# A change to a kernel

A Trainium2 kernel in raw Bass. Each change is traced through the code before it is run; then its result is given, and at the end why.

## The inputs

From the reference program:

~~~python
D_MODEL = 1024
BATCH = 1
SEQ = 2048
DEPTH = 1
DEC_BATCH = 1
DEC_SEQ = 32
PAST_LEN = 512
CHUNK = 64
MIX_WIDTH = D_MODEL
POOL_WIDTH = MIX_WIDTH // 2
POOL_WINDOWS = (2, 4, 8, 16)
POOL_GROUPS = len(POOL_WINDOWS)
POOL_GROUP_WIDTH = POOL_WIDTH // POOL_GROUPS
POOL_HIST = max(POOL_WINDOWS) - 1
SB_WIDTH = MIX_WIDTH - POOL_WIDTH
SB_HEAD_DIM = 64
SB_HEADS = SB_WIDTH // SB_HEAD_DIM
SB_SCALE = 1.0 / math.sqrt(SB_HEAD_DIM)
QBLOCK = 128
D_FF = int(math.ceil(8 * D_MODEL / 3 / 256)) * 256
DEEPNORM_ALPHA = (2 * DEPTH) ** 0.25
DEEPNORM_BETA = (8 * DEPTH) ** -0.25
LN_EPS = 1e-5
kernel_name = "pool_stickbreak_hybrid_stream_step"
_drawn_inputs = setup_inputs
def setup_inputs(seed: int = 0) -> dict:
    key = jax.random.key(seed)
    kk = jax.random.split(key, 20)
    f32 = jnp.float32
    nrm = lambda k, shape: jax.random.normal(k, shape, f32)
    v_col = jnp.concatenate([jnp.ones((POOL_WIDTH + 2 * SB_WIDTH,), f32),
                             jnp.full((SB_WIDTH,), DEEPNORM_BETA, f32)])
    return {
        "x_prompt": nrm(kk[0], (BATCH, SEQ, D_MODEL)),
        "x_sample": nrm(kk[1], (DEC_BATCH, DEC_SEQ, D_MODEL)),
        "cache_k": nrm(kk[2], (DEPTH, DEC_BATCH, PAST_LEN, SB_HEADS, SB_HEAD_DIM)),
        "cache_v": DEEPNORM_BETA * nrm(kk[3], (DEPTH, DEC_BATCH, PAST_LEN, SB_HEADS, SB_HEAD_DIM)),
        "state_pool": nrm(kk[4], (DEPTH, DEC_BATCH, POOL_HIST, POOL_WIDTH)),
        "c_prompt": nrm(kk[5], (BATCH, D_MODEL)),
        "c_sample": nrm(kk[6], (DEC_BATCH, D_MODEL)),
        "w_ada": 0.5 * D_MODEL ** -0.5 * nrm(kk[7], (DEPTH, D_MODEL, 6 * D_MODEL)),
        "b_ada": 0.02 * nrm(kk[8], (DEPTH, 6 * D_MODEL)),
        "w_in": D_MODEL ** -0.5 * nrm(kk[9], (DEPTH, D_MODEL, POOL_WIDTH + 3 * SB_WIDTH)) * v_col,
        "w_pool": POOL_GROUP_WIDTH ** -0.5 * nrm(kk[10], (DEPTH, POOL_GROUPS, POOL_GROUP_WIDTH, POOL_GROUP_WIDTH)),
        "pool_scale": 1.0 + 0.1 * nrm(kk[11], (DEPTH, POOL_WIDTH)),
        "w_o": DEEPNORM_BETA * MIX_WIDTH ** -0.5 * nrm(kk[12], (DEPTH, MIX_WIDTH, D_MODEL)),
        "ln1_g": 1.0 + 0.02 * nrm(kk[13], (DEPTH, D_MODEL)),
        "ln1_b": 0.02 * nrm(kk[14], (DEPTH, D_MODEL)),
        "w_gu": D_MODEL ** -0.5 * nrm(kk[15], (DEPTH, D_MODEL, 2 * D_FF)),
        "w_down": DEEPNORM_BETA * D_FF ** -0.5 * nrm(kk[16], (DEPTH, D_FF, D_MODEL)),
        "ln2_g": 1.0 + 0.02 * nrm(kk[17], (DEPTH, D_MODEL)),
        "ln2_b": 0.02 * nrm(kk[18], (DEPTH, D_MODEL)),
    }
def setup_inputs(seed=0):
    import zlib
    import numpy as np
    out = dict(_drawn_inputs(seed))
    spreads = {}
    factors = {'cache_k': 8.0,
     'cache_v': 7.297,
     'state_pool': 4.718,
     'pool_scale': 5.304,
     'ln1_g': 20.531,
     'ln1_b': 21.55,
     'ln2_g': 23.292,
     'ln2_b': 23.719,
     'w_gu': 3.612,
     'w_down': 3.615}
    for name, (base, spread) in spreads.items():
        noise = np.random.default_rng([zlib.crc32(name.encode()), seed]).standard_normal(out[name].shape)
        drawn = base * np.exp(spread * noise) if base else spread * noise
        out[name] = __import__('jax').numpy.asarray(drawn.astype(out[name].dtype))
    for name, factor in factors.items():
        out[name] = (out[name] * factor).astype(out[name].dtype)
    return out
~~~

## The kernel

This version passes the check below. Parts that the changes do not touch are left out, as marked.

~~~python
import concourse.bass as bass
from concourse import mybir
from contextlib import ExitStack
f32 = mybir.dt.float32
f16 = mybir.dt.float16
bf16 = mybir.dt.bfloat16
i32 = mybir.dt.int32
ALU = mybir.AluOpType
ACT = mybir.ActivationFunctionType
AX = mybir.AxisListType
RMAX = bass.bass_isa.ReduceOp.max
P = 128
D = 1024
KD = D // P
SEQ = 2048
NT = SEQ // P
TS = 32
# ... lines 18 to 21 left out
SBW = 512
HD = 64
NH = SBW // HD
# ... lines 25 to 27 left out
BLK = 512
# ... lines 29 to 31 left out
TOP = 14
# ... lines 33 to 35 left out
def encoder_step(nc, x_prompt, x_sample, cache_k, cache_v, state_pool, c_prompt, c_sample,
# ... lines 37 to 41 left out
    with ctx:
        def sb(name, shape, dt):
            return ctx.enter_context(nc.sbuf_tensor(name, shape, dt))
        def sem(name):
            return ctx.enter_context(nc.semaphore(name))
# ... lines 47 to 52 left out
        ident = sb("ident", [P, P], f32)
        ident_b = sb("ident_b", [P, P], bf16)
# ... lines 55 to 58 left out
        small = sb("small", [P, 112], f32)
        wmax = sb("wmax", [P, 40], f32)
        ones_r = sb("ones_r", [8, P], f32)
        hidden_t = sb("hidden_t", [P, NT + 1, KD, 2, P], f16)
        WORK = 33000
        work = sb("work", [P, WORK], f32)
        ps = ctx.enter_context(nc.psum_tensor("ps", [P, 8, 512], f32))
        def w32(at, n):
            assert at + n <= WORK, (at, n)
            return work[:, at:at + n]
        def w16(at, n):
            assert at + n // 2 <= WORK, (at, n)
            return work[:, at:at + n // 2].bitcast(f16)
        C_NEGHALF, C_SH, C_FH, C_SH2, C_FH2 = 0, 1, 2, 3, 4
        C_SGU, C_SWD, C_SWO, C_SMIX = 5, 6, 7, 8
        C_FGU, C_FWD, C_FWO, C_FMIX, C_SHID, C_FHID = 9, 10, 11, 12, 13, 14
        C_F1, C_F2, C_FWOMIX, C_FDOWN = 15, 16, 17, 18
        C_W = 20
        C_EPS = 19
        C_PSCALE = 24
# ... lines 79 to 81 left out
        C_TS, C_TF = 64, 72
        C_ZNOW = 61
        C_SPARE = 63
        C_Z = 80
        C_INV = 46
        def c1(i, n=1):
            return col[:, i:i + n]
        A_X = [w32(1024 * i, 1024) for i in range(6)] + [w32(22528, 1024), w32(23552, 1024)]
        A_WADA = w32(6144, 16384).rearrange("p (s k n) -> p s k n", s=8, k=KD)
        A_FULL = w32(24576, 4096).rearrange("p (q k n) -> p q k n", q=4, k=2)
        A_HISTROW = w32(28672, 512)
        A_CROW = w32(29184, 128)
        A_BROW = w32(29312, 128)
        A_CSIG = w32(29440, 16)
# ... lines 96 to 102 stand in the diff
        B_U = w32(10240, UW)
        B_S = [w32(12352, UW), w32(14464, UW)]
        B_THL = [w16(23360 + 2048 * s, 4096).rearrange("p (h t) -> p h t", h=2) for s in range(2)]
        B_VT = [w32(12352, TOK), w32(14464, TOK)]
# ... lines 107 to 112 left out
        C_Q = [w16(3072 * e, 2048) for e in range(2)]
        C_K = [w16(3072 * e + 1024, 4096).rearrange("p (h t) -> p h t", h=2) for e in range(2)]
        PRP = 2052
        C_PR = w32(6144, 4 * PRP)
# ... lines 117 to 125 stand in the diff
        C_KS = w32(23728, 128).rearrange("p (h t) -> p h t", h=4)
        C_VN = w32(23856, 512)
        C_SST = w32(24368, 128)
# ... lines 129 to 134 left out
        C_TRI = work[:, 32560:32816].bitcast(bf16)
        MOD_ROW = w32(32304, 256)
# ... lines 137 to 164 left out
        ct_mm, csig_set, ct_set = sem("ct_mm"), sem("csig_set"), sem("ct_set")
        ada_mm, ada_row, mod_turned = sem("ada_mm"), sem("ada_row"), sem("mod_turned")
# ... lines 167 to 184 left out
        vmax_set, mix_max, mix_ar, mix_set = sem("vmax_set"), sem("mix_max"), sem("mix_ar"), sem("mix_set")
        wm_in = [sem("wm_in0"), sem("wm_in1")]
        wm_done = sem("wm_done")
# ... lines 188 to 194 stand in the diff
                                                    sem("scan_set"), sem("prod_set"))
        at_mm, at_act, at_dve, av_mm = sem("at_mm"), sem("at_act"), sem("at_dve"), sem("av_mm")
        o_scaled, o_split, tri_set = sem("o_scaled"), sem("o_split"), sem("tri_set")
# ... lines 198 to 216 left out
        class Steps:
            def __init__(self, eng, sem_):
                self.eng, self.sem, self.n, self.reg, self.lo, self.per = eng, sem_, 0, None, 0, 0
            def done(self, ins):
                ins.then_inc(self.sem, 1)
                self.n += 1
# ... lines 223 to 234 left out
        def moving(k, hl, blk):
            if blk < 4:
                return hidden_t[:, 4 * blk:4 * blk + 4, k, hl, :]
            return hidden_t[:, NT, k, hl, 0:TS]
# ... lines 239 to 242 left out
        UNITS = [(b, kc) for b in range(4) for kc in range(b, -1, -1)]
        NU = len(UNITS)
        NTILE = 4 * NU * NH
        def tile_of(m):
            u, j = m // 4, m % 4
            b, kc = UNITS[u % NU]
            return u, u // NU, b, kc, j, (j + 1) * P if kc == b else BLK
# ... lines 250 to 255 stand in the diff
        ADA_AT = [NU * h + u for h in range(6) for u in (0, 3, 6)][1:17]
        FIN_TURN, FIN_SPREAD = 4 * (6 * NU + 1) + 1, 4 * (6 * NU + 3) + 1
        TOP_COL, TOP_DIAG = small[:, 16:17], small[:, 17:22]
# ... lines 259 to 289 left out
        nv_p = new_v_prompt[0, 0].rearrange("(i p) h d -> i p (h d)", p=P)
# ... lines 291 to 302 left out
        def _(sp):
# ... lines 304 to 306 left out
            def load_ada(s):
                sp.dma_start(A_WADA[:, s, :, :], w_ada_k[:, :, 256 * s:256 * (s + 1)]).then_inc(wada_in[s // 2], 16)
# ... lines 309 to 378 left out
            def load_qk(hp, e):
                r = slice(HD * e, HD * e + HD)
                for half in range(2):
                    rows = slice(HD * half, HD * half + HD)
                    sp.dma_start(C_Q[e][rows, :], q_hl_dram[hp, half, r, :]).then_inc(head_in[e], 16)
# ... lines 384 to 390 stand in the diff
                prompt, sample = (nk_p, nk_s) if c < 4 else (nv_p, nv_s)
                at = slice((c % 4) * P, (c % 4 + 1) * P)
                sp.wait_ge(kvt_out, m + 1)
# ... lines 394 to 451 left out
            def load_ada_piece(i):
                if i:
                    sp.wait_ge(z_mm, 4 * ADA_AT[i - 1] + 1)
                sp.dma_start(C_ADA, w_ada_k[:, :, 2 * D + 256 * i:2 * D + 256 * (i + 1)]).then_inc(ada_in, 16)
            w_o_k = w_o[0].rearrange("(k p) n -> k p n", p=P)
            load_ada_piece(0)
            load_pool(0)
            for h in range(NH):
                for i in range(16):
# ... lines 461 to 470 stand in the diff
                            load_ada_piece(i)
                if h % 2 == 0 and h < NH - 2:
                    load_pool(h // 2 + 1)
                if h == 6:
                    sp.wait_ge(pool_lo, 20)
# ... lines 476 to 482 stand in the diff
                        sp.dma_start(D_RAW[k], w_o_k[k]).then_inc(wo_raw, 16)
            sp.wait_ge(scan_set, NTILE)
            sp.wait_ge(prod_set, NTILE)
            sp.wait_ge(at_mm, NTILE)
# ... lines 487 to 491 left out
            sp.wait_ge(av_mm, NTILE)
# ... lines 493 to 566 left out
        def _(pool):
# ... lines 568 to 600 left out
            for c in range(1, 16):
                s = c % 2
                pool.wait_ge(w_mx, c + 1)
                all_max(small[:, 8 + s:9 + s], small[:, 6 + s:7 + s]).then_inc(w_ar, 1)
            pool.memset(c1(C_SPARE), 0.0)
            def product(m):
                u, h, b, kc, j, w = tile_of(m)
# ... lines 608 to 618 left out
            def head_split(blk, issued):
# ... lines 620 to 625 left out
                pool.wait_ge(o_scaled, blk + 1)
                own.done(pool.tensor_copy(dst[0], st))
                own.wait()
                pool.tensor_tensor(dst[1], st, dst[0], ALU.subtract).then_inc(o_split, 1)
# ... lines 630 to 638 left out
            def rstd_d(ready, done, n, s):
                pool.wait_ge(ready, n)
                rstd(D_STAT[s]).then_inc(done, 1)
            def lo_d(t, s, rows=P):
                pool.wait_ge(d_hi, t + 1)
                pool.tensor_tensor(hidden_t[:, t, :, 1, 0:rows], D_HF[s].rearrange("p (k t) -> p k t", k=KD)[:, :, 0:rows],
                                   hidden_t[:, t, :, 0, 0:rows], ALU.subtract).then_inc(d_lo, 1)
# ... lines 646 to 652 left out
            def lo_hid(grp, j, blk):
                cols, n = blk_cols(grp, blk), blk_width(grp, blk)
                pool.wait_ge(hid_hi, hid_n(grp, j, blk))
                pool.tensor_tensor(E_HID[:, j, 1, cols:cols + n], E_H[:, 0:n], E_HID[:, j, 0, cols:cols + n],
                                   ALU.subtract).then_inc(hid_lo, 1)
# ... lines 658 to 671 left out
        def _(act):
            act.wait_ge(ct_mm, 1)
            act.activation(A_CSIG, ps[:, 6, 0:16], ACT.Sigmoid).then_inc(csig_set, 1)
            def modulate(src_bank, full, t, s, vec, group, done, rows=P):
                for k in range(KD):
                    ins = act.activation(full[:, k * P:k * P + rows],
                                         ps[:, src_bank + k // 4, (k % 4) * P:(k % 4) * P + rows], ACT.Identity,
                                         scale=mod_t[:, vec + 1, k, group:group + 1],
                                         bias=mod_t[:, vec, k, group:group + 1])
                ins.then_inc(done, 1)
            def hi_part(t, full, full_done, hi_done, rows=P):
                act.wait_ge(full_done, t + 1)
                act.activation(hidden_t[:, t, :, 0, 0:rows], full.rearrange("p (k t) -> p k t", k=KD)[:, :, 0:rows],
                               ACT.Identity).then_inc(hi_done, 1)
            def full_a(g, k):
# ... lines 687 to 690 left out
                act.activation(A_FULL[:, k // 2, k % 2, :], ps[:, 4 + k % 4, :], ACT.Identity,
                               scale=mod_t[:, 1, k, 0:1], bias=mod_t[:, 0, k, 0:1]).then_inc(a_full, 1)
            def high_a(g, q):
                act.wait_ge(a_full, 8 * g + 2 * q + 2)
                act.activation(hidden_t[:, 4 * g:4 * g + 4, 2 * q:2 * q + 2, 0, :].rearrange("p i k t -> p k i t"),
                               A_FULL[:, q, :, :].rearrange("p k (i t) -> p k i t", t=P),
                               ACT.Identity).then_inc(a_hi, 1)
# ... lines 698 to 704 left out
            def sample_a():
                act.wait_ge(a_tr, 33)
                for k in range(KD):
                    ins = act.activation(A_SFULL[:, k, :], ps[:, 4, TS * k:TS * (k + 1)], ACT.Identity,
                                         scale=mod_t[:, 1, k, 1:2], bias=mod_t[:, 0, k, 1:2])
                ins.then_inc(a_full, 1)
                act.wait_ge(a_full, 33)
                act.activation(hidden_t[:, NT, :, 0, 0:TS], A_SFULL, ACT.Identity).then_inc(a_hi, 1)
            act.wait_ge(mod_set, 1)
            def w_split(c, s):
                act.wait_ge(w_s, c + 1)
                act.activation(B_HL[s][:, 0:KD * P], B_RAW[s], ACT.Identity,
                               scale=c1(C_W + 2 * s)).then_inc(w_hi, 1)
            def evac(c, s, dst, prompt_at=0, sample_at=SEQ):
                for blk in range(5):
# ... lines 720 to 722 left out
                    act.activation(dst[:, at:at + n], ps[:, blk, 0:n], ACT.Identity,
                                   scale=c1(C_W + 2 * s + 1)).then_inc(proj_out, 1)
            def wpool_evac(g):
                for blk in range(5):
# ... lines 727 to 729 left out
                    act.activation(B_S[g % 2][:, BLK * blk:BLK * blk + n], ps[:, 5 + m % 2, 0:n], ACT.Identity,
                                   scale=c1(C_PSCALE + g)).then_inc(wpool_out, 1)
# ... lines 732 to 745 left out
            def high_part(c, src):
                act.wait_ge(proj_out, 5 * c + 4)
                act.activation(B_THL[c % 2][:, 0, :], src[:, 0:SEQ], ACT.Identity,
                               scale=c1(C_TS + c - 4)).then_inc(t_hi, 1)
# ... lines 750 to 757 left out
            def evac_rows(c, s, blk):
                act.wait_ge(proj_mm, 5 * c + blk + 1)
                at, n = (BLK * blk, BLK) if blk < 4 else (SEQ, TS)
                act.activation(B_VT[s][:, at:at + n], ps[:, blk, 0:n], ACT.Identity,
                               scale=c1(C_W + 2 * s + 1)).then_inc(proj_out, 1)
            def rows_out(m):
# ... lines 764 to 767 left out
                act.activation(B_STG[m % 4][0:rows, 0:n], ps[0:rows, 5 + m % 2, 0:n], ACT.Identity).then_inc(kvt_out, 1)
# ... lines 769 to 799 left out
            def plus(m):
                u, h, b, kc, j, w = tile_of(m)
                n, z = pair_width(m), m % 4
                act.wait_ge(z_mm, m + 2)
                if u >= 3:
                    act.wait_ge(at_mm, 4 * u - 8)
# ... lines 806 to 808 left out
                act.activation(C_A[u % 3][:, j:j + 2, 0:n], ps[:, z:z + 2, 0:n], ACT.Sigmoid,
                               scale=c1(C_Z + 2 * (h // 2) + 1)).then_inc(be_set, 1)
                if j == 0 and u in ADA_AT:
# ... lines 812 to 844 stand in the diff
                    src = C_POOL[:, BLK * q:BLK * (q + 1)].rearrange("p (i t) -> p i t", t=P)
                    dst = hidden_t[:, 4 * q:4 * q + 4, g, 0, :]
                else:
                    src, dst = C_POOL[:, SEQ:TOK], hidden_t[:, NT, g, 0, 0:TS]
                act.activation(dst, src, ACT.Identity, scale=c1(C_SMIX)).then_inc(pool_hi, 1)
            def wo_high(k):
# ... lines 851 to 854 left out
                act.activation(D_WO[k][:, 0, :], D_RAW[k], ACT.Identity, scale=c1(C_SWO)).then_inc(wo_hi, 1)
# ... lines 856 to 860 left out
            blk = 0
            for m in range(NTILE + 9):
                if m % 2 == 0 and m + 2 < NTILE:
# ... lines 864 to 884 stand in the diff
                act.wait_ge(sz_mm, g + 1)
                for dst, sc in ((C_SP[g], -SCALE), (C_SA[g], SCALE)):
                    act.activation(dst[:, 0:PAST], ps[:, 6, 0:PAST], ACT.Sigmoid, scale=sc).then_inc(ssig, 1)
                    act.activation(dst[:, PAST:PAST + TS], ps[:, 7, 0:TS], ACT.Sigmoid, scale=sc).then_inc(ssig, 1)
# ... lines 889 to 894 left out
            def gu_split(n, s, used):
# ... lines 896 to 898 left out
                act.activation(E_GHL[s][:, 0, :, :, :], E_GRAW, ACT.Identity, scale=c1(C_SGU)).then_inc(gu_hi, 1)
            def hidden(grp, j, blk):
# ... lines 901 to 906 left out
                act.activation(E_SIG[:, 0:n], ps[:, 2 * blk, 0:n], ACT.Sigmoid, scale=c1(C_F1)).then_inc(sig_set, 1)
                act.wait_ge(hid_set, m)
                act.activation(E_HID[:, j, 0, cols:cols + n], E_H[:, 0:n], ACT.Identity).then_inc(hid_hi, 1)
# ... lines 910 to 914 left out
            def dn_split(g):
                act.wait_ge(wd_raw[g % 3], 16 * (g // 3 + 1))
                act.activation(E_DHL[slab_home(g)][:, 0, :], E_DRAW[g % 3], ACT.Identity,
                               scale=c1(C_SWD)).then_inc(wd_hi, 1)
                if g and g + 2 < 6 * NF and g % (2 * NF) not in (2 * NF - 2, 2 * NF - 1):
                    load_dn(g + 2)
            def gate_rows(b):
                act.wait_ge(g2_mm, b + 1)
                act.activation(E_G2[:, b, :], ps[:, 4 + 2 * b:6 + 2 * b, :].rearrange("p a n -> p (a n)"),
                               ACT.Identity).then_inc(g2_set, 1)
# ... lines 925 to 966 left out
        def _(v):
# ... lines 968 to 980 left out
            def stats(x, stat, rows, aggr):
                own.done(v.bn_stats(stat[0:rows, 0:6], x[0:rows, 0:512]))
                step(v.bn_stats(stat[0:rows, 6:12], x[0:rows, 512:1024]))
                v.memset(small[:, 64:65], 0.0)
# ... lines 985 to 988 left out
            def xhat_a(t, rows=P):
                x, stat = A_X[t % 8][0:rows, :], A_STAT[t % 8][0:rows, :]
                v.wait_ge(a_rstd, t + 1)
                v.tensor_scalar(x, x, stat[:, 12:13], stat[:, 15:16], ALU.subtract, ALU.mult).then_inc(a_xhat, 1)
            def low_a(g, q):
                v.wait_ge(a_hi, 4 * g + q + 1)
                hi, lo = [hidden_t[:, 4 * g:4 * g + 4, 2 * q:2 * q + 2, half, :].rearrange("p i k t -> p k i t")
# ... lines 996 to 1006 stand in the diff
            own.wait()
            v.memset(small[:, 64:65], 0.0).then_inc(ct_set, 1)
            def mod_scale(vec, top, s_col, f_col, bound):
                flat = [mod_t[:, vec + i, :, :].rearrange("p k b -> p (k b)") for i in range(2)]
                step(v.tensor_tensor(small[:, 4:5], top[:, 0:1], top[:, 1:2], ALU.add))
                step(v.tensor_scalar(c1(bound), small[:, 4:5], LN_ROOT, None, ALU.mult))
                pow2(c1(bound), c1(s_col), c1(f_col))
                own.done(v.tensor_scalar(flat[0], flat[0], c1(s_col), None, ALU.mult))
                return v.tensor_scalar(flat[1], flat[1], c1(s_col), None, ALU.mult)
            def mod_maxima(vec, dst):
                flat = [mod_t[:, vec + i, :, :].rearrange("p k b -> p (k b)") for i in range(2)]
                step(v.tensor_scalar(flat[1], flat[1], 1.0, None, ALU.add))
                own.done(abs_max(dst[:, 0:1], flat[0]))
# ... lines 1020 to 1026 stand in the diff
            ada_rows(0)
            stats_a(0)
            stats_a(1)
            ada_rows(1)
# ... lines 1031 to 1043 left out
            mod_maxima(0, small[:, 0:2]).then_inc(mod_max, 1)
# ... lines 1045 to 1048 left out
            mod_scale(0, small[:, 2:4], C_SH, C_FH, C_BOUND).then_inc(mod_set, 1)
            def prep_max(c):
# ... lines 1051 to 1054 left out
                abs_max(small[:, 6 + s:7 + s], B_RAW[s]).then_inc(w_mx, 1)
# ... lines 1056 to 1072 left out
            def prep_low(c):
                s = c % 2
                v.wait_ge(w_hi, c + 1)
                v.scalar_tensor_tensor(B_HL[s][:, KD * P:2 * KD * P], B_RAW[s], c1(C_W + 2 * s),
                                       B_HL[s][:, 0:KD * P], ALU.mult, ALU.subtract).then_inc(w_lo, 1)
            def pool_rows(g):
# ... lines 1079 to 1094 left out
                v.tensor_tensor(dst[:, 16:first], dst[:, 16:first], B_U[:, 16:first],
                                ALU.subtract).then_inc(pooled_set, 1)
# ... lines 1097 to 1103 left out
            def low_part(c, src):
                v.wait_ge(t_hi, c - 3)
                v.scalar_tensor_tensor(B_THL[c % 2][:, 1, :], src[:, 0:SEQ], c1(C_TS + c - 4), B_THL[c % 2][:, 0, :],
                                       ALU.mult, ALU.subtract).then_inc(t_lo, 1)
# ... lines 1108 to 1120 left out
            v.tensor_copy(small[:, 8:9], ps[:, 3, 4:5]).then_inc(w_ar, 1)
# ... lines 1122 to 1139 left out
            v.tensor_tensor(hidden_t[:, NT, :, 1, 0:TS], A_SFULL, hidden_t[:, NT, :, 0, 0:TS],
                            ALU.subtract).then_inc(a_lo, 1)
# ... lines 1142 to 1181 left out
            v.memset(small[:, 64:65], 0.0).then_inc(mix_max, 1)
            v.memset(small[:, 65:66], 0.0).then_inc(vmax_set, 1)
# ... lines 1184 to 1186 left out
            def mix_scale():
# ... lines 1188 to 1190 left out
                v.memset(small[:, 64:65], 0.0).then_inc(mix_set, 1)
            def scan(m):
                u, h, b, kc, j, w = tile_of(m)
                at = BLK * kc
# ... lines 1195 to 1199 left out
                if kc == b:
                    v.tensor_tensor_scan(row, ps[:, m % 4, w - 1::-1], C_TRI[:, 4 * P - 1:4 * P - w - 1 if j < 3 else None:-1],
                                         1.0, ALU.mult, ALU.max).then_inc(scan_set, 1)
# ... lines 1203 to 1213 stand in the diff
                                             ALU.add))
                if k == FIN_TURN:
# ... lines 1216 to 1236 stand in the diff
                    src = C_POOL[:, BLK * q:BLK * (q + 1)].rearrange("p (i t) -> p i t", t=P)
                    hi, lo = [hidden_t[:, 4 * q:4 * q + 4, g, half, :] for half in range(2)]
                else:
                    src = C_POOL[:, SEQ:TOK]
                    hi, lo = [hidden_t[:, NT, g, half, 0:TS] for half in range(2)]
                v.scalar_tensor_tensor(lo, src, c1(C_SMIX), hi, ALU.mult, ALU.subtract).then_inc(pool_lo, 1)
            def wo_low(k):
                v.wait_ge(wo_hi, k + 1)
                v.scalar_tensor_tensor(D_WO[k][:, 1, :], D_RAW[k], c1(C_SWO), D_WO[k][:, 0, :],
                                       ALU.mult, ALU.subtract).then_inc(wo_lo, 1)
            def fin_maxima():
                top = small[:, 86:91]
# ... lines 1249 to 1258 left out
            def fin_products():
# ... lines 1260 to 1263 left out
                own.done(v.tensor_tensor(c1(C_FDOWN), c1(C_FWD), c1(C_FHID), ALU.mult))
                step(v.tensor_tensor(c1(C_F1), c1(C_FGU), c1(C_FH2), ALU.mult))
                own.done(v.tensor_tensor(c1(C_F2), c1(C_F1), c1(C_SHID), ALU.mult))
# ... lines 1267 to 1270 left out
            for m in range(NTILE + 10):
                if m < NTILE:
                    scan(m)
                if m == 0:
# ... lines 1275 to 1292 stand in the diff
                    wo_low(m - NTILE + 2)
                if m == 224:
                    fin_maxima()
# ... lines 1296 to 1300 left out
            def keys_turned(hp):
                v.wait_ge(ck_mm, hp + 1)
                v.tensor_copy(C_CKT[:, hp, :], ps[:, 6 + hp % 2, :]).then_inc(ck_set, 1)
# ... lines 1304 to 1314 left out
            def sample_out():
# ... lines 1316 to 1319 left out
                v.tensor_tensor(hidden_t[:, NT, 4:8, 1, 0:TS], st, hidden_t[:, NT, 4:8, 0, 0:TS],
                                ALU.subtract).then_inc(so_split, 1)
# ... lines 1322 to 1328 left out
            def front_d(t):
# ... lines 1330 to 1336 left out
                v.scalar_tensor_tensor(D_R[s][r, :], D_X[s][r, :], ALPHA, D_R[s][r, :],
                                       ALU.mult, ALU.add).then_inc(d_res, 1)
                v.wait_ge(d_res, t + 1)
                stats(D_R[s], D_STAT[s], rows, d_aggr1)
            def xhat_d(t):
# ... lines 1342 to 1345 left out
                v.tensor_scalar(D_XH[s][r, :], D_X1[s][r, :], D_STAT[s][r, 12:13], D_STAT[s][r, 15:16],
                                ALU.subtract, ALU.mult).then_inc(d_xhat, 1)
            def back_d(t):
# ... lines 1349 to 1358 left out
                v.scalar_tensor_tensor(D_X1[s][r, :], D_R[s][r, :], stat[r, 15:16], D_LN1[1][r, :],
                                       ALU.mult, ALU.add).then_inc(d_x1, 1)
                v.wait_ge(d_x1, t + 1)
                stats(D_X1[s], stat, rows, d_aggr2)
            def gu_low(n, s):
                v.wait_ge(gu_hi, n + 1)
                v.scalar_tensor_tensor(E_GHL[s][:, 1, :, :, :].rearrange("p k w n -> p (k w n)"),
                                       E_GRAW.rearrange("p k w n -> p (k w n)"), c1(C_SGU),
                                       E_GHL[s][:, 0, :, :, :].rearrange("p k w n -> p (k w n)"),
                                       ALU.mult, ALU.subtract).then_inc(gu_lo, 1)
# ... lines 1369 to 1400 left out
            def dn_low(g):
                v.wait_ge(wd_hi, g + 1)
                home = E_DHL[slab_home(g)]
                v.scalar_tensor_tensor(home[:, 1, :], E_DRAW[g % 3], c1(C_SWD), home[:, 0, :],
                                       ALU.mult, ALU.subtract).then_inc(wd_lo, 1)
# ... lines 1406 to 1408 left out
            def summed(n):
# ... lines 1410 to 1418 left out
                v.scalar_tensor_tensor(E_X1[n % 3][r, :], E_X1[n % 3][r, :], ALPHA, E_TMP[r, :],
                                       ALU.mult, ALU.add).then_inc(e_res, 1)
# ... lines 1421 to 1424 left out
            def normed(n):
# ... lines 1426 to 1429 left out
                v.scalar_tensor_tensor(x, x, stat[:, 15:16], ln2_rows[r, 1, :],
                                       ALU.mult, ALU.add).then_inc(e_y, 1)
# ... lines 1432 to 1467 left out
        def _(pe):
            pe.wait_ge(consts_set, 1)
            pe.wait_ge(cond_in, 48)
            pe.transpose(ps[:, 6, 0:16], A_CROW[0:16, :], ident[0:16, 0:16]).then_inc(ct_mm, 1)
            pe.transpose(ps[:, 7, 64:112], A_BROW[0:48, :], ident[0:48, 0:48]).then_inc(ct_mm, 1)
            def turn_a(g, k):
# ... lines 1474 to 1477 left out
                for i in range(4):
                    mm = pe.transpose(ps[:, 4 + k % 4, P * i:P * (i + 1)], A_X[(4 * g + i) % 8][:, k * P:(k + 1) * P],
                                      ident[:, :])
                mm.then_inc(a_tr, 1)
            pe.wait_ge(ct_set, 1)
            for s in range(8):
                pe.wait_ge(wada_in[s // 2], 32)
# ... lines 1485 to 1499 stand in the diff
            pe.wait_ge(mod_max, 2)
            pe.matmul(ps[:, 3, 0:2], ones_r[0:2, :], TOP_DIAG[0:2, 0:2], start=True, stop=True).then_inc(mod_ar, 1)
            pe.wait_ge(w_mx, 1)
            pe.transpose(ps[0:1, 2, 64:192], small[:, 6:7], ident[:, :]).then_inc(w0_ar, 1)
# ... lines 1504 to 1588 left out
            def scores(m):
                u, h, b, kc, j, w = tile_of(m)
                e = h % 2
                qt = (4 * b + j) * P
                if m % (4 * NU) == 0:
                    pe.wait_ge(head_in[e], 64 * (h // 2) + 64)
                if m >= 4:
                    pe.wait_ge(scan_set, m - 3)
# ... lines 1597 to 1603 stand in the diff
                mm.then_inc(z_mm, 1)
            def turn_weights(k):
                u, h, b, kc, kt, w = tile_of(k)
                j0 = kt if kc == b else 0
# ... lines 1608 to 1618 stand in the diff
                if k == FIN_SPREAD:
                    pe.wait_ge(fin_max, 2)
                    pe.matmul(ps[:, 4 + k % 2, 0:5], ones_r[0:5, :], TOP_DIAG[0:5, 0:5], start=True, stop=True)
                for j in range(j0, 4):
                    mm = pe.transpose(ps[:, 4 + k % 2, j * P:(j + 1) * P], C_A[u % 3][:, j, kt * P:(kt + 1) * P],
                                      ident[:, :])
# ... lines 1625 to 1641 stand in the diff
                if k == 0:
                    pe.wait_ge(o_split, 29)
                    pe.wait_ge(scan_set, NTILE - 2)
                for n in range(2):
                    for xh, wh in TERMS:
                        mm = pe.matmul(ps[:, n, :], hidden_t[:, 0, k, xh, :], D_WO[k][:, wh, 512 * n:512 * (n + 1)],
# ... lines 1648 to 1658 left out
            pe.transpose(ps[0:1, 7, 0:P], small[:, 43:44], ident[:, :]).then_inc(mix_ar, 1)
            pe.wait_ge(mix_max, 2)
            pe.matmul(ps[:, 7, 256:257], ones_r[0:1, :], TOP_DIAG[0:1, 0:1], start=True, stop=True).then_inc(mix_ar, 1)
            for m in range(NTILE + 7):
                if m + 3 < NTILE:
                    scores(m + 3)
                if m == 5:
                    pe.wait_ge(kvt_out, 40)
# ... lines 1667 to 1673 stand in the diff
            first_mix(6)
            first_mix(7)
            def keys_turn(hp):
                pe.wait_ge(smp_in, 80)
                if hp >= 2:
                    pe.wait_ge(ck_set, hp - 1)
                for i in range(4):
                    mm = pe.transpose(ps[:, 6 + hp % 2, i * P:(i + 1) * P], C_CK[:, i, hp * P:(hp + 1) * P], ident[:, :])
# ... lines 1682 to 1694 left out
            def sample_turn(g):
# ... lines 1696 to 1701 left out
                pe.transpose(ps[0:TS, 7, 0:P], C_SA[g][:, PAST:PAST + TS], ident[:, :]).then_inc(sat_mm, 1)
            def sample_weigh():
                pe.wait_ge(sat_set, 4)
                for h in range(NH):
                    g, i, hp = h // 4, h % 4, h // 2
# ... lines 1707 to 1719 left out
            def turn(t, s, src, ready, done, bank0, free, rows=P):
# ... lines 1721 to 1725 left out
                mm.then_inc(done, 1)
# ... lines 1727 to 1743 left out
            pe.wait_ge(scan_set, NTILE)
            mix_out(1, 1)
            pe.wait_ge(o_scaled, 32)
# ... lines 1747 to 1853 left out
~~~

## The check

Each version is built for the chip and then run in the instruction-level simulator with its race detector on. The run must end, and the outputs must be finite and agree with the reference within bounds. A version can fail by a data race, a semaphore race, a deadlock, NaN or inf, wrong values, a read of memory that it has not written, or a refusal by the build. The simulator fills memory that was never written with NaN and refuses most reads of bytes that still belong to an earlier tile.

## Change 1, to the kernel above

~~~diff
--- before.py
+++ after.py
@@ -96,7 +96,8 @@
         A_STAT = [w32(29456 + 16 * i, 16) for i in range(8)]
         A_MROW = w32(29840, 2048)
         A_SFULL = w32(29584, 256).rearrange("p (k t) -> p k t", k=KD)
-        CT = small[:, 96:112].rearrange("p (b k) -> p b k", b=2)
+        CT = hidden_t[:, NT, :, 0, 64:128].bitcast(f32)
+        SEL = small[:, 24:26]
         B_RAW = [w32(6144, 1024), w32(7168, 1024)]
         B_HL = [w16(8192, 2048), w16(9216, 2048)]
         UW = 2112
@@ -117,9 +118,8 @@
         C_A = [w32(at, 2048).rearrange("p (j n) -> p j n", j=4) for at in (24624, 26672, 14352)]
         C_POOL = w32(16400, TOK)
         C_ADA = w32(18480, 2048).rearrange("p (k n) -> p k n", k=KD)
-        C_VRAW = [w32(20528 + D * e, D).rearrange("p (i c) -> p i c", c=HD) for e in range(2)]
-        C_VHL = w16(22576, 4096).rearrange("p (e i c) -> p e i c", e=2, i=NT)
-        C_AT = [w16(28720 + 512 * i, 1024).rearrange("p (h n) -> p h n", h=2) for i in range(4)]
+        C_V = [w32(22576 + D * e, D).rearrange("p (i c) -> p i c", c=HD) for e in range(2)]
+        C_AT = [w32(28720 + 512 * i, 512) for i in range(4)]
         C_ST = [w32(30768, 512), w32(31280, 512)]
         C_OLOW = w32(31792, 512)
         C_QS = w32(23600, 128).rearrange("p (h t) -> p h t", h=4)
@@ -188,7 +188,7 @@
         fin_max, fin_ar, fin_set = sem("fin_max"), sem("fin_ar"), sem("fin_set")
         out_small = sem("out_small")
         head_in = [sem("head_in0"), sem("head_in1")]
-        v_in, v_hi, v_lo, o_low = [sem("v_in0"), sem("v_in1")], sem("v_hi"), sem("v_lo"), sem("o_low")
+        v_in, o_low = [sem("v_in0"), sem("v_in1")], sem("o_low")
         pool_in, pool_hi, pool_lo = sem("pool_in"), sem("pool_hi"), sem("pool_lo")
         ada_in, mod_new = sem("ada_in"), sem("mod_new")
         z_mm, sg_set, be_set, scan_set, prod_set = (sem("z_mm"), sem("sg_set"), sem("be_set"),
@@ -250,6 +250,9 @@
         def pair_width(m):
             u, h, b, kc, j, w = tile_of(m)
             return 2 * P if kc == b and j < 2 else BLK
+        def copied(k):
+            by_dve = (k + 3) // 4
+            return (at_dve, by_dve) if k % 4 == 1 else (at_act, k + 1 - by_dve)
         def ends_block(k):
             u, h, b, kc, kt, w = tile_of(k)
             return kc == 0 and kt == 3
@@ -384,7 +387,7 @@
                     sp.dma_start(C_K[e][rows, :, :], k_hl_dram[hp, :, r, :].rearrange("h p t -> p h t")
                                  ).then_inc(head_in[e], 16)
             def load_v(hp, e):
-                sp.dma_start(C_VRAW[e], nv_p[:, :, bass.ds(hp * P + HD * e, HD)].rearrange("i p c -> p i c")
+                sp.dma_start(C_V[e], nv_p[:, :, bass.ds(hp * P + HD * e, HD)].rearrange("i p c -> p i c")
                              ).then_inc(v_in[e], 16)
             def store_row(m):
                 c, g, slot = m // 5, m % 5, m % 4
@@ -461,10 +464,10 @@
                     if i and ADA_AT[i - 1] == NU * h:
                         load_ada_piece(i)
                 if h and h + 1 < NH:
-                    sp.wait_ge(v_lo, h)
-                    load_v((h + 1) // 2, (h + 1) % 2)
                     sp.wait_ge(z_mm, 4 * NU * h)
                     load_qk((h + 1) // 2, (h + 1) % 2)
+                    sp.wait_ge(av_mm, 4 * NU * h)
+                    load_v((h + 1) // 2, (h + 1) % 2)
                 for u in (3, 6):
                     for i in range(16):
                         if i and ADA_AT[i - 1] == NU * h + u:
@@ -476,7 +479,6 @@
                     sp.wait_ge(at_mm, 4 * ADA_AT[15] + 4)
                 if h == 7:
                     sp.wait_ge(z_mm, 4 * NU * 7)
-                    sp.wait_ge(v_lo, 8)
                     for k in range(KD):
                         if k == 6:
                             sp.wait_ge(av_mm, 4 * NU * 7)
@@ -812,33 +814,28 @@
                     i = ADA_AT.index(u)
                     if i:
                         act.wait_ge(at_mm, 4 * ADA_AT[i - 1] + 2)
-                    act.activation(MOD_ROW[0:2, :], ps[0:2, 0, 256:512], ACT.Identity).then_inc(mod_new, 1)
+                    act.activation(MOD_ROW, ps[:, 0, 256:512], ACT.Identity).then_inc(mod_new, 1)
             def minus(m):
                 u, h, b, kc, j, w = tile_of(m)
                 n, z = pair_width(m), m % 4
                 act.wait_ge(be_set, m // 2 + 1)
                 act.activation(ps[:, z:z + 2, 0:n], ps[:, z:z + 2, 0:n], ACT.Sigmoid,
                                scale=c1(C_Z + 2 * (h // 2))).then_inc(sg_set, 1)
-            def at_high(k):
+            def at_copy(k):
                 u, h, b, kc, kt, w = tile_of(k)
                 j0 = kt * P if kc == b else 0
+                if k == 0:
+                    act.wait_ge(mix_set, 1)
                 act.wait_ge(at_mm, k + 1)
                 if k >= 4:
                     act.wait_ge(av_mm, k - 3)
-                act.activation(C_AT[k % 4][:, 0, j0:BLK], ps[:, 4 + k % 2, j0:BLK], ACT.Identity,
-                               scale=2.0 ** TOP).then_inc(at_act, 1)
-            def v_split(h):
-                e = h % 2
-                act.wait_ge(v_in[e], 16 * (h // 2) + 16)
-                if h >= 2:
-                    act.wait_ge(av_mm, 4 * NU * (h - 1))
-                act.activation(C_VHL[:, e, :, 0:HD], C_VRAW[e], ACT.Identity, scale=c1(C_SMIX)).then_inc(v_hi, 1)
+                act.activation(C_AT[k % 4][:, j0:BLK], ps[:, 4 + k % 2, j0:BLK], ACT.Identity,
+                               scale=c1(C_SMIX)).then_inc(at_act, 1)
             def head_low(blk, k):
                 act.wait_ge(av_mm, k + 1)
                 if blk:
                     act.wait_ge(o_scaled, blk)
-                act.activation(C_OLOW[0:HD, :], ps[HD:P, 6 + blk % 2, :], ACT.Identity,
-                               scale=2.0 ** -TOP).then_inc(o_low, 1)
+                act.activation(C_OLOW[0:HD, :], ps[HD:P, 6 + blk % 2, :], ACT.Identity).then_inc(o_low, 1)
             def pool_high(g, q):
                 act.wait_ge(pool_in, 16 * (g + 1))
                 if q < 4:
@@ -864,21 +861,14 @@
                     plus(m + 2)
                 if m % 2 == 1 and m + 1 < NTILE:
                     minus(m + 1)
-                if 5 <= m < NTILE + 5:
-                    at_high(m - 5)
+                if 5 <= m < NTILE + 5 and m % 4 != 2:
+                    at_copy(m - 5)
                 if m >= 8 and ends_block(m - 8):
                     head_low(blk, m - 8)
                     blk += 1
                 h, at = m // (4 * NU), m % (4 * NU)
                 if NTILE - 3 <= m < NTILE + 5:
                     wo_high(m - NTILE + 3)
-                if m == 2:
-                    act.wait_ge(mix_set, 1)
-                    v_split(0)
-                if m == 12:
-                    v_split(1)
-                if h >= 1 and h + 1 < NH and at == 17:
-                    v_split(h + 1)
                 if h < NH and h % 2 == 0 and 21 <= at < 31 and at % 2 == 1:
                     pool_high(h // 2, (at - 21) // 2)
             def sample_sigmoids(g):
@@ -996,11 +986,14 @@
                           for half in range(2)]
                 v.tensor_tensor(lo, A_FULL[:, q, :, :].rearrange("p k (i t) -> p k i t", t=P), hi,
                                 ALU.subtract).then_inc(a_lo, 1)
+            own.done(v.memset(CT, 0.0))
             for s in range(8):
                 own.done(v.memset(A_STAT[s], 1.0))
             own.wait()
             v.wait_ge(csig_set, 1)
-            v.tensor_tensor(CT.rearrange("p b k -> p (b k)"), ps[:, 6, 0:16], A_CSIG, ALU.mult).then_inc(ct_set, 1)
+            v.tensor_tensor(CT[:, :, 0:2], ps[:, 6, 0:16].rearrange("p (b k) -> p k b", b=2),
+                            A_CSIG.rearrange("p (b k) -> p k b", b=2), ALU.mult).then_inc(ct_set, 1)
+            own.done(v.tensor_reduce(SEL, ident.rearrange("p (i b) -> p b i", i=4)[:, 0:2, :], AX.X, ALU.add))
             v.wait_ge(ct_mm, 2)
             for b in range(2):
                 own.done(v.tensor_copy(mod_t.rearrange("p v k b -> p (v k) b")[:, :, b], ps[:, 7, 64:112]))
@@ -1020,7 +1013,7 @@
                 return abs_max(dst[:, 1:2], flat[1])
             def ada_rows(s):
                 v.wait_ge(ada_mm, s + 1)
-                v.tensor_copy(A_MROW[0:2, 256 * s:256 * (s + 1)], ps[0:2, s % 2, 0:256]).then_inc(ada_row, 1)
+                v.tensor_copy(A_MROW[:, 256 * s:256 * (s + 1)], ps[:, s % 2, 0:256]).then_inc(ada_row, 1)
             def top_of(turned, n):
                 step(v.tensor_reduce(TOP_COL[0:n, :], turned, AX.X, ALU.max))
                 return v.tensor_scalar(TOP_DIAG[0:n, 0:n], ident[0:n, 0:n], TOP_COL[0:n, :], None, ALU.mult)
@@ -1203,11 +1196,11 @@
                 else:
                     v.tensor_tensor_scan(row, ps[:, m % 4, w - 1::-1], row, PRJ[:, j, at + w:at + w + 1],
                                          ALU.mult, ALU.bypass).then_inc(scan_set, 1)
-            def at_low(k):
+            def at_copy(k):
                 u, h, b, kc, kt, w = tile_of(k)
                 j0 = kt * P if kc == b else 0
-                v.wait_ge(at_act, k + 1)
-                if kt == 1 and u in ADA_AT:
+                v.wait_ge(at_mm, k + 1)
+                if u in ADA_AT:
                     i = ADA_AT.index(u)
                     rows = mod_t[:, 2 + i // 4, 2 * (i % 4):2 * (i % 4) + 2, :]
                     own.done(v.tensor_tensor(rows, rows, ps[:, 4 + k % 2, 0:4].rearrange("p (k b) -> p k b", b=2),
@@ -1216,21 +1209,17 @@
                     top_of(ps[0:5, 4 + k % 2, 0:P], 5).then_inc(fin_max, 1)
                 if k == FIN_SPREAD:
                     v.tensor_copy(small[:, 91:96], ps[:, 4 + k % 2, 0:5]).then_inc(fin_ar, 1)
-                v.scalar_tensor_tensor(C_AT[k % 4][:, 1, j0:BLK], ps[:, 4 + k % 2, j0:BLK], 2.0 ** TOP,
-                                       C_AT[k % 4][:, 0, j0:BLK], ALU.mult, ALU.subtract).then_inc(at_dve, 1)
-            def v_low(h):
-                e = h % 2
-                v.wait_ge(v_hi, h + 1)
-                v.scalar_tensor_tensor(C_VHL[:, e, :, HD:P], C_VRAW[e], c1(C_SMIX), C_VHL[:, e, :, 0:HD],
-                                       ALU.mult, ALU.subtract).then_inc(v_lo, 1)
+                if k >= 4:
+                    v.wait_ge(av_mm, k - 3)
+                v.tensor_scalar(C_AT[k % 4][:, j0:BLK], ps[:, 4 + k % 2, j0:BLK], c1(C_SMIX), None,
+                                ALU.mult).then_inc(at_dve, 1)
             def head_out(blk):
                 h, b = blk // 4, blk % 4
                 r = slice(HD * (h % 2), HD * (h % 2) + HD)
                 v.wait_ge(o_low, blk + 1)
                 if blk >= 2:
                     v.wait_ge(o_split, blk - 1)
-                v.scalar_tensor_tensor(C_ST[b % 2][r, :], ps[0:HD, 6 + b % 2, :], 2.0 ** -TOP, C_OLOW[0:HD, :],
-                                       ALU.mult, ALU.add).then_inc(o_scaled, 1)
+                v.tensor_tensor(C_ST[b % 2][r, :], ps[0:HD, 6 + b % 2, :], C_OLOW[0:HD, :], ALU.add).then_inc(o_scaled, 1)
             def pool_low(g, q):
                 v.wait_ge(pool_hi, 5 * g + q + 1)
                 if q < 4:
@@ -1275,18 +1264,12 @@
                     mix_top()
                 if m == 1:
                     mix_scale()
-                if m == 3:
-                    v_low(0)
-                if 6 <= m < NTILE + 6:
-                    at_low(m - 6)
+                if 6 <= m < NTILE + 6 and m % 4 == 3:
+                    at_copy(m - 6)
                 if m >= 9 and ends_block(m - 9):
                     head_out(blk)
                     blk += 1
                 h, at = m // (4 * NU), m % (4 * NU)
-                if m == 14:
-                    v_low(1)
-                if h >= 1 and h + 1 < NH and at == 20:
-                    v_low(h + 1)
                 if h < NH and h % 2 == 0 and 23 <= at < 33 and at % 2 == 1:
                     pool_low(h // 2, (at - 23) // 2)
                 if NTILE - 2 <= m < NTILE + 6:
@@ -1485,15 +1468,16 @@
                 if s >= 2:
                     pe.wait_ge(ada_row, s - 1)
                 for k in range(KD):
-                    mm = pe.matmul(ps[0:2, s % 2, 0:256], CT[:, :, k], A_WADA[:, s, k, :],
-                                   start=(k == 0), stop=(k == KD - 1))
+                    at = TS * (k % 4)
+                    mm = pe.matmul(ps[at:at + TS, s % 2, 0:256], CT[:, k, :], A_WADA[:, s, k, :],
+                                   start=(k < 4), stop=(k >= 4))
                 mm.then_inc(ada_mm, 1)
             pe.wait_ge(ct_set, 2)
             for k in range(4):
                 turn_a(0, k)
             pe.wait_ge(ada_row, 8)
             for q in range(16):
-                mm = pe.transpose(ps[:, 2, 2 * q:2 * q + 2], A_MROW[0:2, q * P:(q + 1) * P], ident[0:2, 0:2])
+                mm = pe.matmul(ps[:, 2, 2 * q:2 * q + 2], A_MROW[:, q * P:(q + 1) * P], SEL, start=True, stop=True)
             mm.then_inc(mod_turned, 1)
             pe.wait_ge(mod_max, 1)
             pe.transpose(ps[0:2, 2, 64:192], small[:, 0:2], ident[:, :]).then_inc(mod_ar, 1)
@@ -1597,7 +1581,8 @@
                 if j == 0 and u in ADA_AT:
                     pe.wait_ge(ada_in, 16 * (ADA_AT.index(u) + 1))
                     for d in range(KD):
-                        pe.matmul(ps[0:2, 0, 256:512], CT[:, :, d], C_ADA[:, d, :], start=(d == 0), stop=(d == KD - 1))
+                        at = TS * (d % 4)
+                        pe.matmul(ps[at:at + TS, 0, 256:512], CT[:, d, :], C_ADA[:, d, :], start=(d < 4), stop=(d >= 4))
                 for half in range(2):
                     mm = pe.matmul(ps[:, m % 4, 0:w], C_Q[e][:, qt:qt + P], C_K[e][:, half, BLK * kc:BLK * kc + w],
                                    start=(half == 0), stop=(half == 1))
@@ -1608,11 +1593,12 @@
                 if kt == 0:
                     pe.wait_ge(prod_set, k + 4)
                 if k >= 2:
-                    pe.wait_ge(at_dve, k - 1)
+                    pe.wait_ge(*copied(k - 2))
                 if kt == 1 and u in ADA_AT:
                     pe.wait_ge(mod_new, ADA_AT.index(u) + 1)
                     for q in range(2):
-                        pe.transpose(ps[:, 4 + k % 2, 2 * q:2 * q + 2], MOD_ROW[0:2, q * P:(q + 1) * P], ident[0:2, 0:2])
+                        pe.matmul(ps[:, 4 + k % 2, 2 * q:2 * q + 2], MOD_ROW[:, q * P:(q + 1) * P], SEL,
+                                  start=True, stop=True)
                 if k == FIN_TURN:
                     pe.wait_ge(fin_max, 1)
                     pe.transpose(ps[0:5, 4 + k % 2, 0:P], small[:, 86:91], ident[:, :])
@@ -1625,17 +1611,19 @@
                 mm.then_inc(at_mm, 1)
             def weigh(k):
                 u, h, b, kc, kt, w = tile_of(k)
-                e = h % 2
+                e, r = h % 2, HD * (kt % 2)
                 j0 = kt * P if kc == b else 0
-                pe.wait_ge(at_dve, k + 1)
+                pe.wait_ge(*copied(k))
                 if k % (4 * NU) == 0:
-                    pe.wait_ge(v_lo, h + 1)
+                    pe.wait_ge(v_in[e], 16 * (h // 2) + 16)
                 if kc == b and kt == 0 and 4 * h + b >= 2:
                     pe.wait_ge(o_scaled, 4 * h + b - 1)
-                pe.matmul(ps[:, 6 + b % 2, j0:BLK], C_VHL[:, e, 4 * kc + kt, :], C_AT[k % 4][:, 0, j0:BLK],
-                          start=(kc == b and kt == 0), stop=(kc == 0 and kt == 3), skip_group_check=True)
-                pe.matmul(ps[0:HD, 6 + b % 2, j0:BLK], C_VHL[:, e, 4 * kc + kt, 0:HD], C_AT[k % 4][:, 1, j0:BLK],
-                          start=False, stop=(kc == 0 and kt == 3), skip_group_check=True).then_inc(av_mm, 1)
+                if kc == b and kt == 1:
+                    pe.matmul(ps[HD:P, 6 + b % 2, 0:P], C_TRI[:, 0:HD], ident_b[:, :], start=True, stop=False,
+                              skip_group_check=True)
+                pe.matmul(ps[r:r + HD, 6 + b % 2, j0:BLK], C_V[e][:, 4 * kc + kt, :], C_AT[k % 4][:, j0:BLK],
+                          start=(kc == b and kt < 2), stop=(kc == 0 and kt >= 2),
+                          skip_group_check=True).then_inc(av_mm, 1)
             def first_mix(k):
                 pe.wait_ge(wo_hi, k + 1)
                 pe.wait_ge(wo_lo, k + 1)
@@ -1667,7 +1655,8 @@
                     pe.wait_ge(mix_set, 1)
                 if 5 <= m < NTILE + 5:
                     turn_weights(m - 5)
-                if m >= 7:
+                if m >= 8 and m % 2 == 0:
+                    weigh(m - 8)
                     weigh(m - 7)
                 if m >= NTILE + 1:
                     first_mix(m - NTILE - 1)
~~~

### Trace

1. Hunks in order.
 - `CT` moves to `hidden_t[:, NT, :, 0, 64:128]` viewed as f32, `[P, 8, 32]`. `SEL` is `small[:, 24:26]`.
 - `C_VRAW`/`C_VHL` become f32 `C_V` at 22576 + 1024e. `C_AT` becomes f32, four slots.
 - `v_hi`, `v_lo` go. `copied(k)` is new.
 - SP: `load_v` targets `C_V` and waits `av_mm`. The `v_lo` wait at h == 7 goes.
 - ACT: full-height `MOD_ROW`, `at_copy`, no `v_split`, no 2^-TOP.
 - DVE: `CT` memset and fill, `SEL` reduce, full-height `A_MROW`, `at_copy` for k%4 == 1, `head_out` as a plain add.
 - PE: ada products over four column tiles, `SEL` matmuls instead of transposes, `weigh` on two 64-row halves, issued in pairs.

2. `CT` bytes. The slice holds 64 f16 = 32 f32 per k, with a byte offset divisible by 4. Printed users of row block NT take `0:TS` = 0:32 (`moving`, `sample_a`, pool parts, `sample_out`), so 64:128 is untouched. The memset is tracked by `own.done`, and `own.wait()` precedes the fill of columns 0:2. Both fill inputs are `(b k) -> k b`, giving `[P,8,2]`. Columns 2:32 stay zero.

3. Is `SEL` ready and correct? `ident` as `(i b)`, i = 4, gives b = 32; the sum over i yields 1 where p%32 == b. DVE has passed `csig_set`, which follows `ct_mm`, which follows PE's `consts_set`, so `ident` exists. The reduce enters `own` before the `own.wait()` ahead of the `ct_set` memset; PE waits `ct_set` 2 before any `SEL` matmul. Whether an unseen line writes `small[:, 24:26]` cannot be told; printed columns are 0:10, 16:22, 43, 64:66, 86:96.

4. Ada sums. k = 0..3 start in quadrants 0..3; k = 4..7 add to the same quadrants. A start clears only its bank × quadrants by the Trainium skill's PSUM page, so four open groups do not disturb each other. M = 32 at starts 0/32/64/96 is a legal column tile. All 128 rows are written, rows 2:32 of each group as zeros. The `SEL` matmul gives out[m,b] = sum of rows 32i+b, the full K sum. `A_MROW` ends at 31888.

5. Ada pieces during attention. `ADA_AT` = 3, 6, 10, ..., 53, all diagonal units, j = 0, w = 128. Columns 256:512 of bank 0 lie outside the pair width 256. The bank is free by `scan_set` m-3. The following score matmul clears bits, but the ada sum is finished and its data stays. ACT reads it after `z_mm` m+2, before `minus(m)`; the next bank 0 writer waits for a scan that follows `minus`. `MOD_ROW` spans 32304:32560, between `C_OLOW` (end 32304) and `C_TRI`. Its reuse waits `at_mm` 4u+2, which follows the `SEL` matmuls of k = 4u+1.

6. `SEL` matmuls in the turn bank: at kt = 1 of a diagonal unit the transposes begin at column 128, leaving 0:4 free. DVE handles exactly k%4 == 1, since k = m-6 with m%4 == 3. `FIN_TURN` = 245 and `FIN_SPREAD` = 253 are also 1 mod 4, so their readers survive.

7. `copied`. k = 0: ACT 1. k = 1: DVE (4//4) = 1. k = 2: ACT 2. k = 4: ACT 4. k = 5: DVE 2. k = 317: DVE 80. k = 319: by_dve 80, ACT 240. ACT's k = m-5 with m%4 != 2 covers the rest. Slot 1 of `C_AT` belongs to DVE alone, and each engine waits `av_mm` k-3 before reuse. PE waits `copied(k-2)` before rewriting bank 4+k%2.

8. Does pairing the weighs deadlock? PE does `weigh(0)`, `weigh(1)` at m = 8 and `weigh(318)`, `weigh(319)` at m = 326, the last trip. `turn_weights(k)` at m = k+5 needs `copied(k-2)`, which needs `weigh(k-6)`; PE has issued at least through k-4. `head_low(3)` at ACT m = 11 needs `av_mm` 4, from PE m = 10, whose scores need `scan_set` 10, served by ACT iterations before 11. DVE's `head_out` at k+9 follows. For block 1 of head 1, `weigh(44)` at m = 52 needs `o_scaled` 4, from DVE m = 48. No printed cycle appears. The waits inside `wo_high` are left out.

9. The two-half product. Diagonal kt = 0 starts rows 0:64 over 0:512. At kt = 1, `C_TRI[:, 0:HD]` against `ident_b` writes rows 64:128, columns 0:128. Is that zero? The scan multiplies then takes max with `C_TRI`: masked keys need 1, unmasked 0, and the triangle sits in the last 128 columns, so 0:64 must be zero for the scans to work.

10. The second start at kt = 1 looks like it undoes the zero. It clears bits, not data, so 0:128 still reads zero. For b = 0 the block ends with kt = 3 at 384:512, and `head_low` adds zeros in 0:128. For b > 0, kc = b-1, kt = 1 overwrites 0:128 where the bits are clear and adds elsewhere. Both are correct. kt = 2 adds to rows 0:64, kt = 3 to rows 64:128. The bank is free for both halves by `o_scaled`, which follows `o_low`.

11. Scaling. Weights now carry `C_SMIX`, and V is plain f32; earlier V carried it and 2^TOP cancelled. ACT waits `mix_set` at k = 0, and DVE wrote the column itself in `mix_scale` at m = 1, where the `step` in `pow2` waits for that write, before m = 7. Both operands are f32, and `head_out` has one PSUM input.

12. V loads. For h = 1 SP waits `av_mm` 40 and loads head 2 into slot 0, last read by head 0. For h = 6 it waits 240 and loads head 7. PE waits `v_in[e]` 16, 32, 48, 64; only one load per slot is in flight. SP is held until PE m = 46 for h = 1; the ada piece for u = 13 was loaded before this wait, and the piece for u = 16 is needed at m = 61. No cycle.

13. First V loads. They now write 22576:24624, overlapping `B_THL[0]` (23360:25408). Its contents are q and k halves stored to DRAM, earlier than the v chunks whose stored rows `load_v` reads. The exact waits are left out. ACT formerly wrote this span after `v_in`, so that span was already free by the time ACT wrote it. Whether it is free at issue rests on the unseen lines.

14. `D_RAW` at h == 7: the lifetime of `C_V[0]` ends at `av_mm` 280, as that of `C_VHL[:, 0]` did, and the wait before k = 6 stands. The dropped `v_lo` wait guarded the vacated 20528:22576.

15. No fault is found in printed lines. The riskiest new access is the initial load into `C_V` over `B_THL[0]`. Next are the double start at kt = 1, closed by bits-not-data clearing, and the unseen use of `small[:, 24:26]`. The forecast is a pass.

Verdict before the run: it passes the check (chance of passing: 77 in 100).

### Result

The version passed the check. It also gave the right result on a Trainium2 chip.

## Why change 1 passed

A near version failed with a data race:

~~~text
PsumBankConflict: PSUM bank conflict (core 0): DVE READ(ps) and the earlier PE WRITE(ps) both use PSUM bank 5, partitions 0-31, and nothing orders them: the earlier instruction is PE instruction #2346 and engine DVE is only synchronized with PE instructions through #2339.
Prior Instruction I-14042 :  PE Matmult wait:S[at_dve]>=0 out=[dt.float32@ps_set+2944:[[4096, 128], [1, 128]]] in=[dt.float32@ident_set:[[128, 128], [1, 128]], dt.float32@work_set+26544:[[33000, 128], [1, 128]]] start_tensor_calc=True stop_tensor_calc=True is_transpose=True tile_size=(128, 128) tile_position=(0, 0)  update:S[at_mm]++1
[cut]
~~~

From that version to this one:

~~~diff
--- before.py
+++ after.py
@@ -252,5 +252,5 @@
             return 2 * P if kc == b and j < 2 else BLK
         def copied(k):
-            by_dve = (k + 2) // 4
+            by_dve = (k + 3) // 4
             return (at_dve, by_dve) if k % 4 == 1 else (at_act, k + 1 - by_dve)
         def ends_block(k):
~~~

The easiest place to break is the hand-back of the two turn banks. The copy out of bank `4 + k % 2` is now split: DVE takes k % 4 == 1 and ACT the rest. PE must therefore wait on the right engine's count before it rewrites the bank, and `pe.wait_ge(*copied(k - 2))` does that. With `by_dve = (k + 3) // 4`, k = 1 gives `at_dve` 1, k = 5 gives 2 and k = 317 gives 80.

The near version's `(k + 2) // 4` gives 0 for k = 1 and 1 for k = 5. It is one short for every k % 4 == 1 and gives the same as the new line for every other k. Its message prints `S[at_dve]>=0`, a wait that holds nothing. The output offset 2944 is 5·512 + 384, and the input 26544 is 24624 + 3·512 + 3·128. The PE write is therefore the j = 3 transpose of `turn_weights(3)`, into bank 5. The unnamed DVE read is likely `at_copy(1)`, which waits only for `at_mm` 2.

The rule comes from the message, and from the Trainium skill's PSUM page: two engines on one bank × quadrant must be ordered. By the code, `weigh(1)` would also have waited for `at_dve` 0 before reading its `C_AT` slot (not run).

The trace in hindsight. The forecast was right. Step 7 decided it: it recounted `copied` at k = 1, 5, 317 and 319 and tied it to the rewrite of bank `4 + k % 2`. One detail of step 10 is wrong: `head_low` only copies rows 64:128 to `C_OLOW`, and the add is in `head_out`; its conclusion stands. Step 15 ranked other accesses above this count, though the near run shows the count to be a fragile point.

Steps 3, 8, 13 and 14 rest partly on left-out lines: other users of `small[:, 24:26]`, the waits in `wo_high`, the first V loads and the place of `D_RAW`. Step 9 infers the zeros of `C_TRI` from the scans. The pass settles these for the simulator, and the separate chip run gave the right result.

To carry over. When copies out of alternating PSUM banks are split between two engines with separate semaphores, evaluate the count function at the first index each engine serves and at the last. A threshold of 0 for a copy that must have finished is no wait at all.
